# A change to a kernel

A Trainium2 kernel in raw Bass. Each change is traced through the code before it is run; then its result is given, and at the end why.

## The inputs

From the reference program:

~~~python
D_MODEL = 1024
BATCH = 1
SEQ = 512
DEPTH = 2
F32 = jnp.float32
N_MIXERS = 4
N_META = 16
EXPAND = 2
D_INNER = EXPAND * D_MODEL
RMS_EPS = 1e-6
LN_EPS = 1e-5
ROPE_THETA = 10000.0
Q_BLOCK = 128
HY_SHORT = 3
HY_EMB = 33
HY_BANDS = (HY_EMB - 1) // 2
HY_HIDDEN = 64
HY_SHORT_DECAY_PCT = 0.3
HY_LONG_DECAY_PCT = 1.5
HY_DECAY_TARGET = 1e-2
HY_FILTER_EPS = 1e-6
DA_HEAD_DIM = 64
DA_V_DIM = 2 * DA_HEAD_DIM
DA_HEADS = D_INNER // DA_V_DIM
DA_QK = DA_HEADS * 2 * DA_HEAD_DIM
DA_NORM_EPS = 1e-5
GDN_HEAD_DIM = 128
GDN_V_HEADS = D_INNER // GDN_HEAD_DIM
GDN_K_HEADS = GDN_V_HEADS // 2
GDN_QK = GDN_K_HEADS * GDN_HEAD_DIM
GDN_SHORT = 3
GDN_CHUNK = 64
CF_WIDTH = 31
N_A = (DEPTH + 3) // N_MIXERS
N_B = (DEPTH + 2) // N_MIXERS
N_C = (DEPTH + 1) // N_MIXERS
N_D = DEPTH // N_MIXERS
DEPTH_2 = 1
HEAD_DIM = 64
NEG_INF = -1e30
Q_BLOCK_2 = 64
A_HEADS = 8
IDX_HEADS = 8
IDX_DIM = 32
DSA_TOPK_MAX = 256
B_HEADS = 8
B_KV_HEADS = 2
B_GROUP = B_HEADS // B_KV_HEADS
CMP_LEN = 32
def setup_inputs(seed=0):
    out = dict(first_inputs(seed))
    for name, value in second_inputs(seed + 1).items():
        if name != "x":
            out[name + "_2"] = value
    return out
def setup_inputs(seed=0):
    import zlib
    import numpy as np
    out = dict(_drawn_inputs(seed))
    spreads = {}
    factors = {'hy_f_b1': 8.0,
     'hy_f_b2': 6.544,
     'hy_f_b3': 5.294,
     'hy_f_freq': 6.596,
     'da_subln': 3.635,
     'norm_mix_2': 4.785,
     'pe_k_2': 8.0,
     'w1_k_2': 2.672,
     'w2_k_2': 2.895,
     'pe_v_2': 3.696,
     'norm_ffn_2': 2.826,
     'b_group_2': 5.207,
     'b_expert_2': 6.355,
     'norm_final_2': 2.825}
    for name, (base, spread) in spreads.items():
        noise = np.random.default_rng([zlib.crc32(name.encode()), seed]).standard_normal(out[name].shape)
        drawn = base * np.exp(spread * noise) if base else spread * noise
        out[name] = jnp.asarray(drawn.astype(out[name].dtype))
    for name, factor in factors.items():
        out[name] = (out[name] * factor).astype(out[name].dtype)
    return out
~~~

## The kernel

This version passes the check below. Parts that the changes do not touch are left out, as marked.

~~~python
import math
import numpy as np
import concourse.bass as bass
from concourse import mybir
from contextlib import ExitStack
F32 = mybir.dt.float32
F32R = mybir.dt.float32r
I32 = mybir.dt.int32
U32 = mybir.dt.uint32
ALU = mybir.AluOpType
ACT = mybir.ActivationFunctionType
AX = mybir.AxisListType
T = 528
# ... lines 14 to 22 left out
NP, NX = 24, 16
# ... lines 24 to 28 left out
class Signals:
    def __init__(self):
        self.handles, self.counts, self.table = {}, {}, {}
    def mark(self, name, *event):
        return self.step(name, event, 1)
    def land(self, name, *event):
        return self.step(name, event, 16)
    def step(self, name, event, by):
        self.counts[name] = self.counts.get(name, 0) + by
        self.table[name, event] = self.counts[name]
        return self.handles.get(name), by
    def reached(self, name, event):
        if self.handles:
            return self.table[name, event]
        return self.table.get((name, event), 0)
# ... lines 44 to 46 left out
    def wait_ge(self, name, *event):
        self.until(name, self.signals.reached(name, event))
# ... lines 49 to 55 left out
    def then_inc(self, handle, by):
        return self
# ... lines 58 to 67 left out
def hi_part(e, hi, src, scale=1.0):
    return e.activation(hi, src, ACT.Copy, bias=0.0, scale=scale)
def lo_part(e, lo, src, hi):
    return e.tensor_tensor(lo, src, hi.bitcast(F32), ALU.subtract)
# ... lines 72 to 90 left out
def build(nc, stack, I, C, out):
    S = Signals()
    mark, land = S.mark, S.land
# ... lines 94 to 98 left out
    def plan(name, *aps):
        first[name] = len(chunks)
        for ap in aps:
# ... lines 102 to 104 left out
            chunks.append(ap)
# ... lines 106 to 169 left out
    NR, NS = 3, 2
    RING = BASE
    raw = [sb(f"wraw{i}", [128, 2048], F32, RING + 8192 * i) for i in range(NR)]
    whi = [sb(f"whi{i}", [128, 2048], F32R, RING + 8192 * (NR + i)) for i in range(NS)]
    wlo = [sb(f"wlo{i}", [128, 2048], F32R, RING + 8192 * (NR + NS + i)) for i in range(NS)]
    upcoming = {}
# ... lines 176 to 179 left out
    def lo_by(i):
        pool = i % 3 == 0 and i != DAO + 1
        if i == first["w1", "v"]:
            pool = False
        elif first["gate", "a", 2] < i <= first["gate", "b", 3] + 1:
            pool = False
        elif first["vgw"] <= i < first["cmp"]:
            pool = i in (first["ki"], first["ka"]) or i > first["gate", "a", 0]
        return ("w.lo.pool", i) if pool else ("w.lo.vec", i)
    def raw_of(i):
        k, c, _ = chunks[i]
        x = raw[i % NR] if i < EX else ex_raw[(i - EX) % ER]
        return x[:, 0:k * c]
    def landing(i):
        if i < EX:
            return f"w.raw{i % NR}"
        return f"w.gather{(i - EX) % ER}" if gathered(i) else f"w.expert{(i - EX) % ER}"
    DAO = first["dao", 0]
    ASIDE = (first["da", 0, 1], first["da", 0, 2], DAO + 2, first["vgw"], first["qi"], first["ki"], first["ka"])
    aside = []
    def split_of(i):
        k, c, _ = chunks[i]
        x = (whi[i % NS], wlo[i % NS])
        if i in ASIDE:
            x = aside[ASIDE.index(i)]
        return [y[:, 0:k * c] for y in x]
    def parts(i):
        return [y.rearrange("p (k c) -> p k c", k=chunks[i][0]) for y in split_of(i)]
    def unsplit(i):
        return raw_of(i).rearrange("p (k c) -> p k c", k=chunks[i][0])
    def each_chunk(engine, last):
        while upcoming[engine] <= min(last, len(chunks) - 1):
# ... lines 212 to 219 stand in the diff
            mix_over(w)
            if i >= EX + 14:
                w.wait_ge("ro.act", "hnt", 3)
            elif i >= EX + 12:
                w.wait_ge("hnd")
            elif i >= EX + 10:
                w.wait_ge("ro.pe", "logits")
        elif i >= NR:
            w.wait_ge(*lo_by(i - NR))
    def sync_weights(e, w, last):
        for i in each_chunk("sync", last):
# ... lines 231 to 234 left out
            dst = raw_of(i).rearrange("p (k c) -> p k c", k=k)
            for where, src in pieces:
                e.dma_start(where(dst), src).then_inc(*land(landing(i), i))
    def gather_weights(e, w, last):
        for i in each_chunk("gather", last):
# ... lines 240 to 243 left out
            dst = raw_of(i).rearrange("p (k c) -> p k c", k=k)
            e.indirect_dma_start(where(dst), None, src, bass.IndirectOffsetOnAxis(index, 0), bounds_check=src.shape[0] - 1,
                                 oob_is_err=False).then_inc(*land(landing(i), i))
    def scalar_weights(e, w, last):
        for i in each_chunk("scalar", min(last, EX - 1)):
            w.wait_ge(landing(i), i)
            if i >= NS and i not in ASIDE:
                w.wait_ge("w.done", next(x for x in range(i - NS, -1, -NS) if x not in ASIDE))
            if i == first["vgw"]:
                all_split(w)
            elif i == first["qi"]:
                w.wait_ge("w.done", DAO + 2)
            elif i == first["ki"]:
# ... lines 257 to 277 stand in the diff
    HN = at
    hn_h, hn_l = (sb(n, [128, 8, T], F32R, HN + 16896 * i) for i, n in enumerate(("hn_h", "hn_l")))
    at += 2 * 16896
    HT = at
    hT = sb("hT", [128, 8, T], F32, at)
    at += 16896
    ident = sb("ident", [128, 128], F32, at)
# ... lines 285 to 287 left out
    vec = sb("vec", [128, VECN], F32, at + 1536)
# ... lines 289 to 293 left out
    ps = stack.enter_context(nc.psum_tensor("ps", [128, 8, 512], F32))
    bank = [ps[:, i, :] for i in range(8)]
# ... lines 296 to 304 left out
    col, V, VPLACE = 0, {}, []
    for name, ap, n in VROWS:
        if col % 128 + n > 128:
            col = (col // 128 + 1) * 128
        V[name] = vec[:, col:col + n]
        VPLACE.append((ap, col // 128, col % 128, n))
# ... lines 311 to 368 left out
    def scalar_inputs(e, w):
        w.wait_ge("in.pool", "ident")
        hi_part(e, identr[:], ident[:]).then_inc(*mark("in.act", "identr"))
        w.wait_ge("in.pool", "rc")
        act(e, rc[:, 4:5], eps6, ACT.Sqrt).then_inc(*mark("in.act", "table"))
        w.wait_ge("in.act", "table")
# ... lines 375 to 384 left out
            e.tensor_copy(vec[:, 128 * b:128 * b + n], vectors_at(b)).then_inc(*mark("in.vec", "vec"))
    def vector_biases(e, w):
        ts(e, hb, V["b_in"][:, 48:64], 0.5, None, ALU.mult).then_inc(*mark("in.vec", "hb"))
        e.tensor_tensor(mb, V["conv_w1"], V["b_in"][:, 0:48], ALU.mult).then_inc(*mark("in.vec", "mb0"))
        w.wait_ge("in.vec", "mb0")
        e.tensor_tensor(mb, mb, V["conv_b"], ALU.add).then_inc(*mark("in.vec", "mb"))
# ... lines 391 to 426 left out
    def scalar_norm0(e, w):
# ... lines 428 to 432 left out
        for k in range(8):
            w.wait_ge("n0.vec", "scaled", k)
            hi_part(e, halves(hn_h[:, k, :]), scaled_in(k)).then_inc(*mark("n0.act", "hi", k))
    def vector_scaled(e, w, k):
# ... lines 437 to 445 left out
        e.scalar_tensor_tensor(scaled_in(k), halves(hT[:, k, :]), V["pre0"][:, k:k + 1], pairs[3][:, :, 0:264], ALU.mult,
                               ALU.mult).then_inc(*mark("n0.vec", "scaled", k))
    def vector_norm0(e, w):
        vector_scaled(e, w, 0)
        vector_scaled(e, w, 1)
        for k in range(8):
            w.wait_ge("n0.act", "hi", k)
            lo_part(e, halves(hn_l[:, k, :]), scaled_in(k), halves(hn_h[:, k, :])).then_inc(*mark("n0.vec", "lo", k))
# ... lines 454 to 484 left out
    for j in range(8):
        if 2 <= j <= 4:
            HY.append(("net", j - 2, len(HY)))
# ... lines 488 to 507 left out
    def tensor_hyena(e, w):
        for kind, x, step in HY:
# ... lines 510 to 526 left out
            w.wait_ge(*lo_by(n))
# ... lines 528 to 545 left out
    def scalar_hyena(e, w):
        for kind, x, step in HY:
            w.wait_ge("in.vec", "mb")
            if kind == "net":
                w.wait_ge("hy.vec", "angle", x)
                act(e, hid0[:, 0:530], fa[:], ACT.Sin).then_inc(*mark("hy.act", "net", x))
                if x == 2:
                    first_norm_over(w)
                    w.wait_ge("hy.act", "net", 2)
                    for hi, src in hdn_pieces(slice(0, 64)):
                        hi_part(e, hi, src).then_inc(*mark("hy.act", "hdn"))
# ... lines 557 to 559 left out
    def scalar_unit(e, w, x, step):
        last = first["hyo", 0] - 1
# ... lines 562 to 572 left out
        if s < 3:
# ... lines 574 to 578 left out
            act(e, halves(u[:, 1:T + 1]), src, ACT.Identity, bias=V["b_in"][:, q:q + 1]).then_inc(*mark("hy.act", "u", x))
            act(e, halves(cc[:]), src, ACT.Identity, bias=mb[:, q:q + 1],
                scale=V["conv_w1"][:, q:q + 1]).then_inc(*mark("hy.act", "evicted", x))
        else:
# ... lines 583 to 585 left out
            act(e, halves(cc[:]), src, ACT.Identity, bias=V["b_in"][:, 48 + c:49 + c]).then_inc(*mark("hy.act", "evicted", x))
# ... lines 587 to 590 left out
            e.scalar_tensor_tensor(x, y, -c, x, ALU.mult, ALU.add).then_inc(*mark("vec"))
# ... lines 592 to 597 left out
        for kind, x, step in HY:
# ... lines 599 to 614 left out
    def vector_unit(e, w, x):
        j, s, h = x
        c, q = 2 * j + h, 16 * s + 2 * j + h
        if x == (5, 1, 0):
            w.wait_ge("hy.act", "hdn")
            for (hi, src), (lo, _) in zip(hdn_pieces(slice(0, 64)), hdn_pieces(slice(64, 128))):
                lo_part(e, lo, src, hi).then_inc(*mark("hy.vec", "hdn"))
# ... lines 622 to 624 left out
        if s == 3:
            e.scalar_tensor_tensor(cc[:], th[h][:], 1.0, cc[:], ALU.add, ALU.mult).then_inc(*mark("hy.vec", "silu", x))
            w.wait_ge("hy.vec", "silu", x)
            e.scalar_tensor_tensor(gg[:, c, :], gg[:, c, :], 0.5, cc[:], ALU.mult, ALU.mult).then_inc(*mark("hy.vec", "done", x))
# ... lines 629 to 637 left out
    def gpsimd_hyena(e, w):
        last = first["hyo", 0] - 1
# ... lines 640 to 642 left out
        for kind, x, step in HY:
# ... lines 644 to 647 left out
            if x == (6, 0, 0):
                w.wait_ge("hy.act", "net", 2)
                first_norm_over(w)
                for y, part in zip((mats_h, mats_l), C["mats"]):
                    e.dma_start(flat(y[0][:]), part[:, 0:1064]).then_inc(*land("mats0"))
# ... lines 653 to 657 left out
    def sync_hyena(e, w):
        last = first["hyo", 0] - 1
# ... lines 660 to 932 left out
        hi, lo, src = (flh[i], fll[i], fsum[i][:]) if i < 2 else (flx[0:9], flx[0:9], fsum[i][0:9])
        w.wait_ge("cv.act", "fl", c, i)
        lo_part(e, lo[:], src, hi[:]).then_inc(*mark("cv.vec", "fl", c, i))
    def tensor_freq(e, w, c, z, part):
# ... lines 937 to 954 left out
        for slot in range(2):
# ... lines 956 to 959 left out
            for t, ((tiles, left_), kind) in enumerate(terms):
# ... lines 961 to 964 left out
                last = e.matmul(out, lhsT=left_, rhs=x[:, kind, :], start=False, stop=t == len(terms) - 1)
# ... lines 966 to 1040 left out
    def scalar_out(e, w, c, h):
        w.wait_ge("cv.vec" if c == 7 else "cv.pool", "y", c, h)
        hi_part(e, yh[:, 2 * c + h, :], gg[:, 2 * c + h, :]).then_inc(*mark("cv.act", "y", c, h))
# ... lines 1044 to 1054 left out
    def vector_skip(e, w, c, h):
# ... lines 1056 to 1058 left out
        e.scalar_tensor_tensor(v, v, V["skip"][:, ch:ch + 1], y_of(c, h), ALU.mult, ALU.add).then_inc(*mark("cv.vec", "skip", c, h))
# ... lines 1060 to 1067 left out
    def gpsimd_out(e, w, c, h):
# ... lines 1069 to 1071 left out
        lo_part(e, yl[:, ch, :], g, yh[:, ch, :]).then_inc(*mark("cv.pool", "yl", c, h))
# ... lines 1073 to 1198 left out
    def gpsimd_head(e, w):
        w.wait_ge(*lo_by(HEAD - 1))
# ... lines 1201 to 1203 left out
    def gpsimd_conv(e, w):
        w.wait_ge("hy.pool", "vv", (7, 2, 1))
        w.wait_ge("hy.vec", "done", (7, 2, 1))
        w.wait_ge(*lo_by(HEAD - 2))
# ... lines 1208 to 1213 left out
        w.wait_ge(*lo_by(HEAD))
# ... lines 1215 to 1218 left out
        for i in range(1, 3):
            for y, part in zip((mats_h, mats_l), C["mats"]):
                e.dma_start(flat(y[1][:, 2 * i - 2:2 * i]), part[:, 1064 * i:1064 * i + 1064]).then_inc(*land(f"mats{i}"))
# ... lines 1222 to 1255 left out
    A = FREE
# ... lines 1257 to 1279 left out
    def sync_hyo(e, w):
# ... lines 1281 to 1285 left out
        w.wait_ge(*lo_by(first["hyo", 5]))
        w.wait_ge(*lo_by(first["hyo", 7]))
        e.dma_start(cs_t[:], C["rope"][0]).then_inc(*land("rope"))
        e.dma_start(sn_t[:], C["rope"][1]).then_inc(*land("rope"))
        sync_weights(e, w, first["da", 1, 0] + 1)
    def tensor_hyo(e, w):
# ... lines 1292 to 1295 left out
        for m in range(8):
# ... lines 1297 to 1300 left out
            w.wait_ge(*lo_by(n))
# ... lines 1302 to 1331 left out
    def scalar_hyo(e, w):
        scalar_weights(e, w, first["hyo", 1])
        conv_over(w)
        for m in range(8):
# ... lines 1336 to 1340 left out
            if m == 6:
                w.wait_ge("in.pool", "eps")
                act(e, stat[:, 40:41], eps6, ACT.Sqrt).then_inc(*mark("hyo.act", "table"))
# ... lines 1344 to 1346 left out
    def vector_tile(e, w, m, i):
# ... lines 1348 to 1353 left out
        ts(e, oT[:, m, c], out_half(m, i), V["post0"][:, m:m + 1], None, ALU.mult).then_inc(*mark("hyo.vec", "evicted", m, i))
# ... lines 1355 to 1358 left out
    def vector_hyo(e, w):
        conv_over(w)
        for m in range(8):
# ... lines 1362 to 1368 left out
            if m == 3:
# ... lines 1370 to 1373 left out
                ts(e, stat[:, 3:4], V["subln"], 0.5 * (1.0 - LAM_INIT), None, ALU.mult).then_inc(*mark("hyo.vec", "lam1"))
# ... lines 1375 to 1381 left out
    def vector_low(e, w, z, k):
        c = slice(*HALF[z])
        w.wait_ge("n1.act", "hi", z, k)
        e.scalar_tensor_tensor(hn_l[:, k, c], hT[:, k, c], V["pre1"][:, k:k + 1], hn_h[:, k, c].bitcast(F32), ALU.mult,
# ... lines 1386 to 1399 left out
    def scalar_step(e, w, z, k):
        c = slice(*HALF[z])
        w.wait_ge("n1.vec", "h", z, k)
        hi_part(e, hn_h[:, k, c], hT[:, k, c], V["pre1"][:, k:k + 1]).then_inc(*mark("n1.act", "hi", z, k))
        w.wait_ge("w.done", first["hyo", 7])
        act(e, sq8[:, k, c], hT[:, k, c], ACT.Square).then_inc(*mark("n1.act", "sq", z, k))
    og = sb("og", [128, 16, L], F32, A)
    at = A + 32768
    qk_h, qk_l, vt_h, vt_l, zb = [], [], [], [], []
    for i in range(2):
        qk_h.append(sb(f"qk_h{i}", [128, L + T], F32R, at))
        qk_l.append(sb(f"qk_l{i}", [128, L + T], F32R, at + 4160))
        vt_h.append(sb(f"vt_h{i}", [128, 5, 128], F32R, at + 8320))
        vt_l.append(sb(f"vt_l{i}", [128, 5, 128], F32R, at + 10880))
        zb.append(sb(f"zb{i}", [128, L], F32, at + 13440))
# ... lines 1415 to 1426 left out
    at += 2112 + 1024
    assert at <= TOP
    spare = [RING + 8192 * i + 4096 for i in range(7)]
    cs_t, sn_t, qr0, qs0, p1a, p1b, ov = (sb(f"sp{i}", [128, T], F32, s) for i, s in enumerate(spare))
    p1 = [p1a, p1b]
    sc = [ps[:, 2 + 2 * m:4 + 2 * m, :] for m in range(2)]
# ... lines 1433 to 1441 stand in the diff
    values = ov[:, 16:T].rearrange("p (j d) -> p j d", j=4)
    QR, QS = (qr0, qr1), (qs0, qs1)
    def on(engines, *x):
        return ("on", engines, *x)
    DA = [("unit", 0, s, i) for s in range(3) for i in range(2)]
    DA += [("unit", 0, 3, 0), ("norm", 0), ("unit", 0, 3, 1), ("plain", 0, 0), ("plain", 0, 1), ("z", 0, 3, 0), ("rotated", 0, 0), ("silu", 0, 0), ("z", 0, 3, 1),
           ("rotated", 0, 1), ("silu", 0, 1), ("v16", 0), ("turn_v", 0), ("low_v", 0)]
    for h in range(15):
        for i in range(4):
            if i == 1 and h:
                DA.append(("pv", h - 1))
            if h < 15:
                DA.append(("unit", h + 1, i, 0))
# ... lines 1455 to 1468 stand in the diff
                DA.append(("unit", h + 1, i, 1))
            DA.append(("weigh", h, i))
            if i == 3 and h < 15:
# ... lines 1472 to 1478 stand in the diff
                DA.append(("rotated", h + 1, i - 1))
    def of(kind, *heads):
# ... lines 1481 to 1497 stand in the diff
    da_turn = {x: n for n, x in enumerate(x for x in DA_OF["T"] if x[0] in ("turn_v", "turn_p", "normal"))}
    da_turn_at = list(da_turn)
    def unit_free(w, h, s, i):
        if h or s:
            h, s = (h, s - 1) if s else (h - 1, 3)
            w.wait_ge("da.vec" if s == 3 else "da.act", "unit", h, s, i)
    def turn_free(w, x):
        if da_turn[x]:
            was, *of = da_turn_at[da_turn[x] - 1]
            w.wait_ge("da.vec", {"turn_v": "v0", "turn_p": "pT", "normal": "normal"}[was], *of)
# ... lines 1508 to 1511 left out
    def sync_da(e, w):
        for kind, h, *of in DA_OF["S"]:
            if kind != "unit":
# ... lines 1515 to 1517 left out
            if s < 2 and i == 1:
                width = unit_at(s, i)[0]
                w.wait_ge("da.act", "unit", h, s, 1)
                if h:
                    w.wait_ge("da.vec", "turned", h - 1, s)
# ... lines 1523 to 1526 left out
    def tensor_first(e, w, s, i, k):
# ... lines 1528 to 1530 left out
        w.wait_ge(*lo_by(n))
        w.wait_ge("n1.vec", "lo", i, k)
        t = mm3(e, first_bank(s, i)[:, 0:half], (wh[:, k, :], wl[:, k, :]), (hn_h[:, k, a:a + half], hn_l[:, k, a:a + half]), k == 0, k == 7)
        if k == 7:
            t.then_inc(*(mark("w.done", n) if i else mark("da.pe", "unit", 0, s)))
# ... lines 1536 to 1558 left out
    def tensor_da(e, w):
        tensor_first_head(e, w)
        for x in DA_OF["T"]:
# ... lines 1562 to 1565 left out
            elif kind == "unit" and (h or of[0] == 3):
# ... lines 1567 to 1571 left out
                w.wait_ge(*lo_by(n))
# ... lines 1573 to 1580 left out
                else:
                    t.then_inc(*mark("da.pe", "unit", h, s))
            elif kind == "v16":
                w.wait_ge("da.act", "unit", h, 2, 1)
# ... lines 1585 to 1588 left out
            elif kind == "turn_v":
                w.wait_ge("da.act", "unit", h, 2, 1)
# ... lines 1591 to 1596 left out
            elif kind == "scores":
                i, = of
                w.wait_ge("da.vec", "qk", h, 0)
                w.wait_ge("da.vec", "qk", h, 1)
# ... lines 1601 to 1603 left out
                qk = (qk_h[b], qk_l[b])
                for y in range(2):
                    ks = slice(L + 264 * y, L + 264 * y + 264)
                    for l, r in ((0, 0), (0, 1), (1, 0)):
                        for m in range(2):
                            c = slice(64 * m, 64 * m + 64)
                            t = e.matmul(sc[m][:, y, 0:264], lhsT=qk[l][c, q], rhs=qk[r][c, ks], start=(l + r == 0), stop=(l == 1))
                            if y and l:
                                t.then_inc(*mark("da.pe", "scores", h, i, m))
            elif kind == "turn_p":
# ... lines 1614 to 1625 left out
                e.transpose(mbank[0:16, c], p[:, 0:16], ident[:]).then_inc(*mark("da.pe", "p16", h, i))
            elif kind == "pv":
# ... lines 1628 to 1635 left out
                t.then_inc(*mark("da.pe", "pv", h))
            elif kind == "mean_sq":
                w.wait_ge("da.act", "sq", h)
                for j in range(4):
                    t = e.matmul(mbank[:, 384 + j:385 + j], lhsT=sq[b][:, 128 * j:128 * j + 128], rhs=ones[:, 0:1], start=True, stop=True)
                t.then_inc(*mark("da.pe", "ms", h))
# ... lines 1642 to 1647 stand in the diff
            elif kind == "part":
                tensor_part(e, w, of[0], h)
    def dao_bank(m):
        return bank[m % 6]
    def tensor_part(e, w, m, k):
        n = first["dao", m]
# ... lines 1654 to 1665 stand in the diff
            t.then_inc(*mark("w.done", n))
    def tensor_normal(e, w, h, b):
        w.wait_ge("da.vec", "rms", h // 4)
        for j in range(4):
            t = e.matmul(b[:, 128 * j:128 * j + 128], lhsT=ms[:, 4 * h + j:4 * h + j + 1].broadcast_to([128, 128]), rhs=ident[:], start=True, stop=True)
        t.then_inc(*mark("da.pe", "normal", h))
    def vector_normal(e, w, h, b):
        w.wait_ge("da.pe", "normal", h)
        w.wait_ge("da.vec", "og", h)
        e.tensor_tensor(og[:, h, :], og[:, h, :], b, ALU.mult).then_inc(*mark("da.vec", "normal", h))
    def scalar_first(e, w, s, i):
# ... lines 1677 to 1680 left out
        else:
            w.wait_ge("da.pe", "unit", 0, s)
        act(e, (QR[0], QR[1], ov)[s][:, sl], first_bank(s, i)[:, 0:half], ACT.Copy,
            scale=0.125 if s == 0 else 1.0).then_inc(*mark("da.act", "unit", 0, s, i))
    def scalar_first_head(e, w):
# ... lines 1686 to 1700 left out
            scalar_first(e, w, s, 1)
        scalar_weights(e, w, first["da", 1, 0])
        w.wait_ge("n1.pe", "sum")
        act(e, rt2, bank[6][:, 304:309], ACT.Sqrt, bias=eps6, scale=1.0 / D).then_inc(*mark("n1.act", "sqrt"))
        act(e, stat[:, 41:42], eps6, ACT.Exp).then_inc(*mark("n1.act", "table"))
        for z in range(2):
# ... lines 1707 to 1712 stand in the diff
            b = h % 2
            if kind == "z" or kind == "unit" and h:
                s, i = of
                n = first["da", h, s]
                width, half, a = unit_at(s, i)
                sl = slice(half * i, half * i + half)
                src = pbank[i][:, 0:half]
                scalar_weights(e, w, min(n + 1, first["dao", 0] - 1))
                if s == 3:
                    w.wait_ge("da.vec", "unit", h, s, i)
                elif i:
                    w.wait_ge("w.done", n)
                else:
                    w.wait_ge("da.pe", "unit", h, s)
                if s < 2:
                    if h:
                        w.wait_ge("da.vec", "qk", h - 1, s)
                    act(e, QR[s][:, sl], src, ACT.Copy, scale=0.125 if s == 0 else 1.0).then_inc(*mark("da.act", "unit", h, s, i))
                elif s == 2:
# ... lines 1732 to 1734 left out
                    act(e, ov[:, sl], src, ACT.Copy).then_inc(*mark("da.act", "unit", h, s, i))
                else:
                    if h or i:
                        w.wait_ge("da.vec", "silu", *((h, 0) if i else (h - 1, 1)))
                    act(e, tz[:], zb[b][:, sl], ACT.Tanh, scale=0.5).then_inc(*mark("da.act", "unit", h, s, i))
            elif kind == "rotated":
# ... lines 1741 to 1743 left out
                w.wait_ge("da.vec", "turned", h, s)
                if h >= 2:
                    w.wait_ge("da.pe", "scores", h - 2, 3, 1)
                hi_part(e, qk_h[b][:, d], QR[s][:, 0:width]).then_inc(*mark("da.act", "qk", h, s))
            elif kind == "turn_v":
                w.wait_ge("da.vec", "v0", h)
                if h >= 2:
                    w.wait_ge("da.pe", "pv", h - 2)
                hi_part(e, vt_h[b][:, 0:4, :], values).then_inc(*mark("da.act", "v", h))
            elif kind == "v16":
# ... lines 1754 to 1756 left out
                if h >= 2:
                    w.wait_ge("da.pe", "pv", h - 2)
                hi_part(e, vM[b][0:16], mbank[0:16, 384:512], rt2[0:16, 0:1]).then_inc(*mark("da.act", "v16", h))
            elif kind == "scores":
# ... lines 1761 to 1768 left out
            elif kind == "weigh":
# ... lines 1770 to 1774 left out
            elif kind == "turn_p":
# ... lines 1776 to 1778 left out
                if h:
                    w.wait_ge("da.pe", "pv", h - 1)
                hi_part(e, pT_h[:, :, c], tbank.rearrange("p (j q) -> p j q", j=4)).then_inc(*mark("da.act", "pT", h, i))
                if i == 3:
                    w.wait_ge("da.pe", "p16", h, 3)
                    if h == 0:
                        w.wait_ge("da.pool", "gaps")
                    hi_part(e, pM[0:16], mbank[0:16, :]).then_inc(*mark("da.act", "pM", h))
            elif kind == "pv":
                w.wait_ge("da.pe", "pv", h)
                act(e, og[:, h, :], mbank, ACT.Copy).then_inc(*mark("da.act", "og", h))
                if h >= 2:
                    w.wait_ge("da.pe", "ms", h - 2)
# ... lines 1792 to 1797 stand in the diff
                w.wait_ge("da.vec", "normal", h)
                w.wait_ge("w.done", DAO - 1)
                hi_part(e, ogh[:, h, :], og[:, h, :]).then_inc(*mark("dao.act", "hi", h))
            elif kind == "mean_sq" and h % 4 == 3:
                c = ms[:, 4 * h - 12:4 * h + 4]
                w.wait_ge("da.vec", "ms", h)
                act(e, c, c, ACT.Sqrt, bias=eps5, scale=1.0 / 128).then_inc(*mark("da.act", "rms", h // 4))
    def vector_da(e, w):
# ... lines 1806 to 1822 left out
        for kind, h, *of in DA_OF["V"]:
            b = h % 2
            if kind == "z" or kind == "unit" and h:
# ... lines 1826 to 1828 left out
                if s == 3:
# ... lines 1830 to 1832 left out
                    else:
                        w.wait_ge("da.pe", "unit", h, s)
                    w.wait_ge("n1.act", "r", 0)
                    w.wait_ge("n1.act", "r", 1)
                    e.tensor_tensor(zb[b][:, sl], pbank[i][:, 0:256], rrb[:, 16 + 256 * i:272 + 256 * i], ALU.mult).then_inc(*mark("da.vec", "unit", h, s, i))
            elif kind == "silu":
                i, = of
                sl = slice(256 * i, 256 * i + 256)
                w.wait_ge("da.act", "unit", h, 3, i)
                e.scalar_tensor_tensor(zb[b][:, sl], tz[:], 1.0, zb[b][:, sl], ALU.add, ALU.mult).then_inc(*mark("da.vec", "silu", h, i))
            elif kind == "plain":
                s, = of
                width = L if s == 0 else T
                w.wait_ge("da.pool", "rope", h, s)
                e.tensor_tensor(QR[s][:, 0:width], QR[s][:, 0:width], QS[s][:, 0:width], ALU.add).then_inc(*mark("da.vec", "first", s))
            elif kind == "rotated":
# ... lines 1849 to 1851 left out
                w.wait_ge("da.pool", "rope", h, s)
                if h == 0:
# ... lines 1854 to 1856 left out
                    e.tensor_tensor(QR[s][:, 0:width], QR[s][:, 0:width], rrb[:, T - width:T], ALU.mult).then_inc(*mark("da.vec", "turned", h, s))
                else:
                    e.tensor_tensor(QR[s][:, 0:width], QR[s][:, 0:width], QS[s][:, 0:width], ALU.add).then_inc(*mark("da.vec", "turned", h, s))
                w.wait_ge("da.act", "qk", h, s)
                lo_part(e, qk_l[b][:, d], QR[s][:, 0:width], qk_h[b][:, d]).then_inc(*mark("da.vec", "qk", h, s))
# ... lines 1862 to 1865 left out
            elif kind == "low_v":
                w.wait_ge("da.act", "v", h)
                lo_part(e, vt_l[b][:, 0:4, :], values, vt_h[b][:, 0:4, :]).then_inc(*mark("da.vec", "v", h))
                if h == 0 and s == 1:
                    for t in (cs_t, sn_t):
                        e.tensor_tensor(t[:], t[:], rrb[:], ALU.mult).then_inc(*mark("n1.vec", "rope"))
# ... lines 1872 to 1875 left out
            elif kind == "scores":
# ... lines 1877 to 1880 left out
                if h or i >= 2:
                    w.wait_ge("da.pe", "p16", *((h, i - 2) if i >= 2 else (h - 1, i + 2)))
                for m in range(2):
                    w.wait_ge("da.pe", "scores", h, i, m)
                    e.tensor_reduce(mx[:, m:m + 1], sc[m][:, :, 0:264], AX.XY, ALU.max, negate=True).then_inc(*mark("da.vec", "max", h, i, m))
            elif kind == "weigh":
# ... lines 1887 to 1893 left out
            elif kind == "weighed":
# ... lines 1895 to 1899 left out
            elif kind == "turn_p":
# ... lines 1901 to 1903 left out
                lo_part(e, pT_l[:, :, c], tbank.rearrange("p (j q) -> p j q", j=4), pT_h[:, :, c]).then_inc(*mark("da.vec", "pT", h, i))
                if i == 3:
                    w.wait_ge("da.act", "pM", h)
                    lo_part(e, pM[32:48], mbank[0:16, :], pM[0:16]).then_inc(*mark("da.vec", "pM", h))
            elif kind == "pv":
                w.wait_ge("da.act", "og", h)
                w.wait_ge("da.vec", "silu", h, 1)
                e.scalar_tensor_tensor(og[:, h, :], og[:, h, :], stat[:, 3:4], zb[b][:], ALU.mult, ALU.mult).then_inc(*mark("da.vec", "og", h))
            elif kind == "mean_sq":
                w.wait_ge("da.pe", "ms", h)
                e.tensor_copy(ms[:, 4 * h:4 * h + 4], mbank[:, 384:388]).then_inc(*mark("da.vec", "ms", h))
                if h % 4 == 3:
                    c = ms[:, 4 * h - 12:4 * h + 4]
                    w.wait_ge("da.act", "rms", h // 4)
                    e.reciprocal(c, c).then_inc(*mark("da.vec", "rms", h // 4))
            elif kind == "normal":
                vector_normal(e, w, h, tbank)
            elif kind == "last":
# ... lines 1922 to 1927 stand in the diff
                elif h < 7:
                    w.wait_ge("da.pe", "pv", 14)
                elif h < 11:
                    w.wait_ge("da.pe", "scores", 15, 3, 1)
                else:
                    w.wait_ge("da.pe", "pv", 15)
                w.wait_ge("dao.act", "hi", h)
                lo_part(e, ogl[:, h, :], og[:, h, :], ogh[:, h, :]).then_inc(*mark("dao.vec", "lo", h))
    def gpsimd_da(e, w):
        w.wait_ge("n1.act", "r", 0)
        for x in (*vM, pM[:]):
            e.memset(x.bitcast(F32), 0.0).then_inc(*mark("da.pool", "gaps"))
        w.own("da.pool")
        for kind, h, *of in DA_OF["G"]:
# ... lines 1942 to 1947 left out
            elif kind == "turn_p" and of[0] == 3:
# ... lines 1949 to 1953 left out
            if kind == "unit":
                s, i = of
                lo_weights(e, w, "pool", min(first["da", h, s] + 1, first["dao", 0] - 1))
                if s < 2 and i == 1:
                    width = unit_at(s, i)[0]
                    c = slice(T - width, T)
                    w.wait_ge("rope")
                    if h:
                        w.wait_ge("n1.vec", "rope")
                    w.wait_ge(f"swap{s}", h)
                    e.tensor_tensor(QR[s][:, 0:width], QR[s][:, 0:width], cs_t[:, c], ALU.mult).then_inc(*mark("da.pool", "rope", h, s))
                    e.tensor_tensor(QS[s][:, 0:width], QS[s][:, 0:width], sn_t[:, c], ALU.mult).then_inc(*mark("da.pool", "rope", h, s))
# ... lines 1966 to 1972 left out
    aside.append([sb("aside3h", [128, 768], F32R, A + 92160), sb("aside3l", [128, 768], F32R, A + 29184)])
    aside.append(aside[2])
    aside.append([sb(f"aside4{x}", [128, 1024], F32R, A + 83968 + 4096 * j) for j, x in enumerate("hl")])
    swaps = sb("swaps", [128, 2, 128], F32, A + 24576 + 3392)
    aside.append([sb("aside5h", [128, 1024], F32R, A + 61952), sb("aside5l", [128, 1024], F32R, A + 40960)])
# ... lines 1978 to 2006 left out
    def tensor_dao(e, w):
# ... lines 2008 to 2012 left out
        w.wait_ge(*lo_by(n))
# ... lines 2014 to 2038 left out
    def scalar_dao(e, w):
        all_split(w)
        for m in range(8):
            scalar_weights(e, w, weights_beside(m))
            if m == 5:
                act(e, st2[:, 8:9], eps6, ACT.Sqrt).then_inc(*mark("dao.act", "table"))
# ... lines 2045 to 2049 left out
    def vector_dao_tile(e, w, m, i=None):
# ... lines 2051 to 2056 left out
        ts(e, oT2[:, m, c], dao_out(m, i), V["post1"][:, m:m + 1], None, ALU.mult).then_inc(*mark("dao.vec", "evicted", *tile(m, i)))
# ... lines 2058 to 2067 left out
                e.tensor_copy(pf[:], pi[:]).then_inc(*mark("vec"))
# ... lines 2069 to 2089 left out
    def gpsimd_dao(e, w):
# ... lines 2091 to 2099 left out
        for m in range(8):
            lo_weights(e, w, "pool", weights_beside(m))
            if m in (1, 3):
                w.wait_ge("dao.act", "sin", m)
                ts(e, tabs[:, m, :], tabs[:, m, :], frq[:, m:m + 1], None, ALU.mult).then_inc(*mark("dao.pool", "table", m))
    def tables_there(w):
        w.wait_ge("dao.act", "sin", 2)
        w.wait_ge("dao.pool", "table", 1)
        w.wait_ge("dao.pool", "table", 3)
# ... lines 2109 to 2128 left out
    assert B + 51200 <= TOP
# ... lines 2130 to 2179 left out
    def left(w, x):
        if x == 0:
            w.wait_ge("px.act", "left", 0)
        elif x < 9:
            w.wait_ge("px.vec", "turned", PX[x][2])
# ... lines 2185 to 2196 left out
    def tensor_project_part(e, w, x, k, z=None):
# ... lines 2198 to 2201 left out
        w.wait_ge(*lo_by(n))
# ... lines 2203 to 2241 left out
    def vector_parts(e, w, rot):
        x = rotated_at[rot]
        hi, lo, tab, scale, _ = ROT[rot]
# ... lines 2245 to 2247 left out
        else:
            w.wait_ge("n2.vec", "table", tab + 1)
# ... lines 2250 to 2261 left out
    def scalar_project(e, w, x):
# ... lines 2263 to 2268 left out
        elif x > 9 and rot is not None and ROT[rot][4]:
            left(w, x)
            hi_part(e, ROT[rot][4][0], turning(rot)[0][:]).then_inc(*mark("px.act", "plain", rot))
    def scalar_rotated(e, w, rot):
# ... lines 2273 to 2280 left out
        hi_part(e, ROT[rot][0], src).then_inc(*mark("px.act", "turned", rot))
# ... lines 2282 to 2311 left out
    def vector_project(e, w, x):
# ... lines 2313 to 2323 left out
        elif x in values_at:
            e.tensor_tensor(vraw[x][:], b, rr2[:], ALU.mult).then_inc(*mark("px.vec", "left", x))
        else:
            r = turning(rot)[0]
            if rot >= 10:
                w.wait_ge("px.vec", "turned", rot - 2)
# ... lines 2330 to 2335 left out
        hi, lo = ROT[rot][0:2]
# ... lines 2337 to 2536 left out
                    e.scalar_tensor_tensor(tabs_r[:, t, :], tabs[:, t, :], 1.0, rr2[:], ALU.mult, ALU.mult).then_inc(*mark("n2.vec", "table", t))
# ... lines 2538 to 2634 left out
    def quarter(x, m):
        return x[:, 512 * m:512 * m + 512]
# ... lines 2637 to 2745 left out
    def weighed(w, n, r):
# ... lines 2747 to 2775 left out
        to, of = place_of(n, 0)
# ... lines 2777 to 2780 left out
        to, of = place_of(n, 1)
        w.wait_ge("at.pe", "turned", n, 1)
        place_free(w, n)
        e.tensor_copy(to, of).then_inc(*mark("at.vec", "turned", n))
# ... lines 2785 to 3428 left out
    def vector_router(e, w):
# ... lines 3430 to 3485 left out
        earlier, up_to = scan[1][:, 15:47], scan[1][:, 16:48]
# ... lines 3487 to 3526 left out
        table = bank[6][:, 0:2 * NP]
# ... lines 3528 to 3607 left out
        e.scalar_tensor_tensor(s, s, 1.0, b[:, 0:256], ALU.add, ALU.mult).then_inc(*mark("mo.vec", "silu", n))
# ... lines 3609 to 3825 left out
        upcoming.update(sync=0, gather=0, scalar=0, vec=0, pool=0, choose=0)
    begin()
    for engine in (sync, scalar, vector, gpsimd, tensor):
        engine(Dry(), Waits(Dry(), S))
    for name in S.counts:
        S.handles[name] = stack.enter_context(nc.semaphore("s_" + name.replace(".", "_")))
# ... lines 3832 to 3854 left out
    lo, hi = math.log(1e-2) / 1.5, math.log(1e-2) / 0.3
    deltas = np.abs(np.linspace(lo, hi, E, dtype=np.float32))
    decay = np.exp(-t * deltas[None, :]).astype(np.float32)
    both = np.zeros((2, 265, E), np.float32)
    both[0] = decay[0:265]
# ... lines 3860 to 3939 left out
    arrays, I, C = {}, {}, {}
# ... lines 3941 to 3943 left out
        I[name] = nc.dram_tensor("in_" + name, a.shape, mybir.dt.from_np(a.dtype), kind="ExternalInput").ap()
# ... lines 3945 to 3952 left out
~~~

## The check

Each version is built for the chip and then run in the instruction-level simulator with its race detector on. The run must end, and the outputs must be finite and agree with the reference within bounds. A version can fail by a data race, a semaphore race, a deadlock, NaN or inf, wrong values, a read of memory that it has not written, or a refusal by the build. The simulator fills memory that was never written with NaN and refuses most reads of bytes that still belong to an earlier tile.

## Change 1, to the kernel above

~~~diff
--- before.py
+++ after.py
@@ -212,8 +212,10 @@
             upcoming[engine] += 1
             yield upcoming[engine] - 1
     def raw_free(w, i):
-        if DAO <= i < DAO + NR:
-            rotations_over(w)
+        if i == DAO:
+            w.wait_ge("da.vec", "qk", 15, 0)
+        elif DAO < i < DAO + NR:
+            w.wait_ge("da.pool", "rope", 15, 1)
         if i >= EX + ER:
             w.wait_ge("w.done", i - ER)
         elif i >= EX + NR:
@@ -257,21 +259,13 @@
                 w.wait_ge("dao.act", "sin", 3)
             elif i == first["ka"]:
                 w.wait_ge("w.done", DAO + 7)
-            if i == DAO:
-                rotations_over(w)
-            elif i == DAO + 1:
-                w.wait_ge("da.vec", "p", 14, 2)
-            elif i == DAO + 2:
+            if i == DAO + 2:
                 w.wait_ge("da.pe", "pv", 15)
             hi_part(e, split_of(i)[0], raw_of(i)).then_inc(*mark("w.hi", i))
     def lo_weights(e, w, engine, last):
         for i in each_chunk(engine, min(last, EX - 1)):
             if lo_by(i)[0] == f"w.lo.{engine}":
                 w.wait_ge("w.hi", i)
-                if i == DAO:
-                    w.wait_ge("da.vec", "p", 14, 3)
-                elif i == DAO + 1:
-                    w.wait_ge("da.vec", "v", 15)
                 hi, lo = split_of(i)
                 lo_part(e, lo, raw_of(i), hi).then_inc(*mark(*lo_by(i)))
     at = RING + 8192 * 7
@@ -1433,9 +1427,7 @@
     tbank, mbank, pbank = bank[6], bank[7], [bank[0], bank[1]]
     def p1_of(h, i):
         return p1[i % 2] if h < 15 else (qr1, qs1)[i % 2]
-    def rotations_over(w):
-        w.wait_ge("da.vec", "qk", 15, 0)
-        w.wait_ge("da.vec", "qk", 15, 1)
+    assert DAO % NR == 2 and DAO % NS == 0
     aside.append([sb(f"aside2{x}", [128, 2048], F32R, A + 67584 + 8192 * j) for j, x in enumerate("hl")])
     ogh = sb("ogh", [128, 16, L], F32R, HN)
     ogl = sb("ogl", [128, 16, L], F32R, A + 32768)
@@ -1455,14 +1447,14 @@
             if i:
                 DA.append(("turn_p", h, i - 1))
             elif h:
-                DA.append(on("AG", "turn_p", h - 1, 3))
+                DA.append(("turn_p", h - 1, 3))
             if i == 2 and h:
                 DA.append(("mean_sq", h - 1))
             if i == 3 and h < 15:
                 DA.append(("v16", h + 1))
+            if i == 3 and h == 14:
+                DA += [("hi_q", DAO, 0), ("hi_q", DAO, 1)]
             DA.append(("scores", h, i))
-            if i == 0 and h:
-                DA.append(on("TV", "turn_p", h - 1, 3))
             if i == 3 and h < 15:
                 DA.append(("silu", h + 1, 0))
             if h < 15:
@@ -1472,7 +1464,7 @@
                 DA.append(("turn_v", h + 1))
             DA.append(("weighed", h, i))
             if i == 3 and h < 15:
-                DA += [("low_v", h + 1), ("silu", h + 1, 1)]
+                DA += [("low_v", h + 1), ("silu", h + 1, 1)] if h < 14 else [("lo_q", DAO, 0), ("lo_q", DAO, 1)]
             if i == 2 and h > 4:
                 DA.append(("normal", h - 5))
             if i in (1, 2) and h < 15:
@@ -1481,17 +1473,23 @@
         return [(kind, h) for h in heads]
     def parts_of(*heads):
         return [("part", k, m) for k in heads for m in range(2)]
-    DA += [("hi_w", DAO), ("turn_p", 14, 3), ("scores", 15, 0), ("lo_w", DAO), ("weigh", 15, 0), *of("og_hi", 0, 1), ("hi_w", DAO + 1), ("weighed", 15, 0),
-           *of("og_lo", 0, 1)]
-    DA += [("pv", 14), ("turn_p", 15, 0), ("scores", 15, 1), ("part", 0, 0), ("part", 1, 0), ("lo_w", DAO + 1), ("weigh", 15, 1), *of("og_hi", 2, 3, 4),
-           ("weighed", 15, 1), *of("og_lo", 2, 3)]
-    DA += [("turn_p", 15, 1), ("mean_sq", 14), ("scores", 15, 2), ("part", 0, 1), ("part", 1, 1), *parts_of(2, 3), *of("og_lo", 4), ("weigh", 15, 2),
-           *of("og_hi", 5, 6), ("weighed", 15, 2), *of("og_lo", 5, 6), ("normal", 10), ("normal", 11)]
-    DA += [("turn_p", 15, 2), ("scores", 15, 3), *parts_of(4, 5, 6), ("weigh", 15, 3), ("table", 15), *of("og_hi", 7, 8), ("weighed", 15, 3),
-           *of("og_lo", 7, 8)]
-    DA += [("turn_p", 15, 3), *of("og_hi", 9, 10, 11), *of("og_lo", 9, 10), *parts_of(7), ("pv", 15), *parts_of(8), *of("og_lo", 11), ("mean_sq", 15),
-           ("hi_w", DAO + 2), *parts_of(9, 10), ("last", 12), ("last", 13), ("og_hi", 12), ("og_lo", 12), *parts_of(11), ("last", 14), ("og_hi", 13), ("og_lo", 13),
-           ("last", 15), ("og_hi", 14), ("og_lo", 14), ("og_hi", 15), ("og_lo", 15), ("lo_w", DAO + 2), *parts_of(12, 13, 14, 15)]
+    def quarters(kind, n, *m):
+        return [(kind, n, x) for x in m]
+    DA += [("scores", 15, 0), on("V", "weigh", 15, 0), ("turn_p", 14, 3), on("A", "weigh", 15, 0), on("T", "beside", 10),
+           *quarters("hi_q", DAO + 1, 0), *of("og_hi", 0), ("weighed", 15, 0)]
+    DA += [("scores", 15, 1), on("V", "beside", 10), ("weigh", 15, 1), *of("og_lo", 0), ("weighed", 15, 1), on("TA", "pv", 14)]
+    DA += [("turn_p", 15, 0), ("scores", 15, 2), *of("og_hi", 1), *of("og_lo", 1), on("V", "weigh", 15, 2), ("turn_p", 15, 1), on("A", "weigh", 15, 2),
+           on("T", "beside", 11), *of("og_hi", 2, 3), ("weighed", 15, 2)]
+    DA += [("scores", 15, 3), ("part", 0, 0), ("part", 1, 0), on("T", "mean_sq", 14), on("T", "turn_p", 15, 2), on("V", "beside", 11),
+           *quarters("lo_q", DAO + 1, 0), on("V", "mean_sq", 14), *of("og_lo", 2), on("V", "weigh", 15, 3), on("VAG", "turn_p", 15, 2), on("A", "weigh", 15, 3),
+           on("A", "table", 15), *of("og_hi", 4), ("part", 0, 1), ("part", 1, 1), *parts_of(2), *of("og_lo", 3), ("weighed", 15, 3), ("silu", 15, 1), ("low_v", 15)]
+    DA += [("turn_p", 15, 3), *parts_of(3), *of("og_hi", 5, 6), *quarters("hi_q", DAO + 1, 1), *quarters("hi_q", DAO, 2), *of("og_lo", 4),
+           *quarters("lo_q", DAO + 1, 1), *of("og_lo", 5), on("V", "pv", 14), ("pv", 15), *of("og_hi", 7, 8), *quarters("hi_q", DAO + 1, 2, 3),
+           *quarters("hi_q", DAO, 3), *of("og_hi", 9, 10, 11), *parts_of(4, 5), on("T", "mean_sq", 15), *of("og_lo", 6), on("V", "mean_sq", 15),
+           *of("og_lo", 7), on("A", "mean_sq", 15), *quarters("lo_q", DAO, 2), *quarters("lo_q", DAO + 1, 2), *of("og_lo", 8), ("hi_w", DAO + 2), *parts_of(6, 7, 8),
+           ("last", 12), ("last", 13), *of("og_lo", 9, 10, 11), *quarters("lo_q", DAO, 3), *quarters("lo_q", DAO + 1, 3), ("og_hi", 12), ("og_lo", 12),
+           *parts_of(9, 10), ("last", 14), ("og_hi", 13), ("og_lo", 13), ("last", 15), ("og_hi", 14), ("og_lo", 14), ("og_hi", 15), ("og_lo", 15),
+           ("lo_w", DAO + 2), *parts_of(11, 12, 13, 14, 15)]
     def order_of(engine):
         return [x[2:] if x[0] == "on" else x for x in DA if x[0] != "on" or engine in x[1]]
     DA_OF = {engine: order_of(engine) for engine in "TVAGS"}
@@ -1642,6 +1640,9 @@
             elif kind == "normal":
                 turn_free(w, x)
                 tensor_normal(e, w, h, tbank)
+            elif kind == "beside":
+                w.wait_ge("da.vec", "unit", 15, 3, h % 2)
+                tensor_normal(e, w, h, bank[h % 2])
             elif kind == "last":
                 w.wait_ge("da.act", "exp", 15, 3, 1)
                 tensor_normal(e, w, h, bank[2 + h % 4])
@@ -1654,12 +1655,12 @@
         wh, wl = parts(n)
         if k == 0:
             if m < 2:
-                w.wait_ge("da.vec", "unit", 15, 3, m)
+                w.wait_ge("da.vec", "normal", 10 + m)
             elif m < 6:
                 w.wait_ge("da.vec", "normal", 12 + (m + 2) % 4)
             else:
                 w.wait_ge("dao.vec", "evicted", m - 6)
-        w.wait_ge(*lo_by(n))
+        w.wait_ge(*(("w.lo.vec", n, k // 4) if m < 2 and k < 12 else lo_by(n)))
         w.wait_ge("dao.vec", "lo", k)
         t = mm3(e, dao_bank(m), (wh[:, k, :], wl[:, k, :]), (ogh[:, k, :], ogl[:, k, :]), k == 0, k == 15)
         if k == 15:
@@ -1707,6 +1708,28 @@
             a, b = HALF[z]
             w.wait_ge("n1.pe", "r", z)
             act(e, rrb[:, a:b], bank[7 - z][:, 0:b - a], ACT.Copy).then_inc(*mark("n1.act", "r", z))
+    def scalar_split(e, w, n, m):
+        if m == 0:
+            assert upcoming["scalar"] == n
+            upcoming["scalar"] += 1
+            w.wait_ge(landing(n), n)
+            w.wait_ge("w.done", n - NS)
+        elif m == 2 and n == DAO:
+            w.wait_ge("da.vec", "turned", 15, 0)
+        elif m == 2:
+            w.wait_ge("da.vec", "p", 14, 2)
+        hi_part(e, quarter(split_of(n)[0], m), quarter(raw_of(n), m)).then_inc(*mark("w.hi", n, m))
+    def vector_split(e, w, n, m):
+        if m == 0:
+            assert upcoming["vec"] == n
+            upcoming["vec"] += 1
+        elif m == 2 and n == DAO:
+            w.wait_ge("da.vec", "p", 14, 3)
+        elif m == 2:
+            w.wait_ge("da.vec", "v", 15)
+        w.wait_ge("w.hi", n, m)
+        hi, lo = split_of(n)
+        lo_part(e, quarter(lo, m), quarter(raw_of(n), m), quarter(hi, m)).then_inc(*(mark("w.lo.vec", n, m) if m < 3 else mark(*lo_by(n))))
     def scalar_da(e, w):
         scalar_first_head(e, w)
         for kind, h, *of in DA_OF["A"]:
@@ -1792,6 +1815,8 @@
                 act(e, sq[b][:, 0:L], mbank, ACT.Square).then_inc(*mark("da.act", "sq", h))
             elif kind == "hi_w":
                 scalar_weights(e, w, h)
+            elif kind == "hi_q":
+                scalar_split(e, w, h, *of)
             elif kind == "table":
                 act(e, stat[:, 40:41], eps6, ACT.Sqrt).then_inc(*mark("da.act", "table"))
             elif kind == "og_hi":
@@ -1922,6 +1947,10 @@
                 vector_normal(e, w, h, bank[2 + h % 4])
             elif kind == "lo_w":
                 lo_weights(e, w, "vec", h)
+            elif kind == "lo_q":
+                vector_split(e, w, h, *of)
+            elif kind == "beside":
+                vector_normal(e, w, h, bank[h % 2])
             elif kind == "og_lo":
                 if h < 4:
                     w.wait_ge("da.pe", "scores", 14, 3, 1)
~~~

### Trace

1. Hunks in order.
   - `raw_free`: the ring DMA for `DAO` waits on `qk 15,0`, and those for `DAO+1` and `DAO+2` on pool `rope 15,1`.
   - `scalar_weights`/`lo_weights`: the special waits for `DAO` and `DAO+1` go.
   - `rotations_over` is replaced by an assert.
   - The DA list: `turn_p h-1,3` moves before `scores h,0` on T and V. Quarter splits, `beside 10/11` and a new tail order appear.
   - `tensor_da`: `beside` uses bank[0] and bank[1]. `tensor_part` waits on `normal 10+m` and per-quarter `w.lo.vec`.
   - `scalar_split` and `vector_split` are new, with dispatch lines on A and V.

2. Ring geometry. `spare[i] = RING + 8192*i + 4096` puts cs_t in raw0, sn_t in raw1, qr0 in raw2, qs0 in whi0, p1a in whi1, p1b in wlo0 and ov in wlo1. Each is 528 columns, at columns 1024..1551 of its slot. Quarters 0 and 1 (columns 0..1023) are clear of them; quarter 2 and the first 16 columns of quarter 3 are not. The assert values put `DAO` on raw2/whi0/wlo0, `DAO+1` on raw0/whi1/wlo1 and `DAO+2` on raw1. The removed waits agree: `p 14,2` guarded p1a for `DAO+1`, and `p 14,3` guarded p1b for `DAO`.

3. Are the shorter DMA waits enough? `DAO` overwrites qr0. Its last reader is the V `lo_part` marked `qk 15,0`, which waited for A's hi. `DAO+1` overwrites cs_t and `DAO+2` sn_t. Both are last read by gpsimd's two multiplies marked `rope 15,1`, and `reached` gives the second count. The previous chunk is covered by `w.wait_ge(*lo_by(i - NR))`, since lo follows hi. Could sync stop before issuing the swap that `rope 15,1` needs? The old wait on `qk 15,1` needed the same swap, so the old order already put these chunks after it.

4. Split targets. `hi_q DAO,0` waits `w.done DAO-2` and `DAO+1,0` waits `w.done DAO-1`, the former owners of whi0/wlo0 and whi1/wlo1. At m=2, hi of `DAO` waits `turned 15,0`, the last read of qs0. Hi of `DAO+1` waits `p 14,2`; lo of `DAO` waits `p 14,3`; lo of `DAO+1` waits `v 15`. In both engine orders quarter 3 follows quarter 2, so its 16 columns are covered too.

5. Counters. A's last unit calls stop at `first["dao",0]-1`, so `upcoming["scalar"] == DAO` after `unit 15,3,0`, which stands before `hi_q DAO,0`. Then it becomes DAO+1, DAO+2, and `hi_w DAO+2` continues. V reaches `lo_q DAO,0` after both `unit 15,3` entries; its call is among the omitted lines, so its assert is not proved here. `lo_by`: DAO%3 is 2 and `DAO+1` is excluded, so both are `w.lo.vec`. Quarter 3 marks `lo_by(n)`. V's lo marks run D0, D1, E0, E1, D2, E2, D3, E3 on one FIFO engine (D = `DAO`, E = `DAO+1`), so each count names one completed prefix.

6. `tensor_part`. k covers columns 128k..128k+127; k=0 is in quarter 0, k=7 in quarter 1, k=11 in quarter 2, and k=12..15 wait for the whole. This matches `k // 4`. T needs og_lo k as well. Every V entry that T's parts need stands before any V entry that waits on a later T entry: og_lo 0,1 before `scores 15,3`; og_lo 4,5 and E1 before V's `pv 15`; D2, E2, og_lo 8 before `last 12`; og_lo 9..11, D3, E3 before `last 14`.

7. Banks 0 and 1. `beside 10` writes bank 0 after V `unit 15,3,0`, and `beside 11` bank 1 after `unit 15,3,1`. A's reads of those banks (`unit 15,2`) precede the T matmuls that replaced them. Part k=0 waits `normal 10` and `normal 11`. `da_turn` leaves `beside` out, which is right as tbank is not touched. T's `beside 10` precedes `scores 15,1`, and V's follows V's `scores 15,1`: no circle. Banks 2..5 keep the `exp 15,3,1` and `normal 12..15` guards.

8. ogl overlay. ogl[h] starts at A+32768+2048h. Head buffers there are qk_h0 0..4160, qk_l0 to 8320, vt_h0 to 10880, vt_l0 to 13440, zb0 to 15488. V's `pv 14`, which reads zb0, has moved late. Does og_lo overwrite zb0 first? og_lo 5 ends at 12288; og_lo 6 (12288..14336) is the first to touch zb0, and V has `pv 14` before it. The `pv 14` T wait covers vt buffers. og_lo 7 needs `scores 15,3,1` for the following qk. It closes by a narrow placement.

9. Late `silu 15,1` and `low_v 15`. Only `pv 15`, `lo_q DAO+1,2` and T's `pv 15` need them, and V runs both before `turn_p 15,3`. tz has no later writer. `mean_sq 14` on V precedes V's `pv 14`, but A squares mbank itself, so the statistic does not use the scaled og. rms group 3 is formed after `ms 15`, and A's sqrt waits it.

10. mbank (bank 7). In the loop, V's ms read precedes V's `weighed h,2`, and T's `turn_p h,2` needs that p. Now `weighed 15,2` precedes V `mean_sq 14`, while T runs `mean_sq 14` directly before `turn_p 15,2`, which transposes into `mbank[0:16, c]`. The Trainium skill's PSUM page says two engines on one bank and quadrant collide. Is there an explicit `ms` wait in T's `turn_p`? Those lines are left out. The V order permits such a wait, as `mean_sq 14` stands before V's `turn_p 15,2`. This stays open, not a shown fault.

11. Moved `turn_p h-1,3`. T needs p of `h-1,3`, already made by V; V needs A's pT and pM, and A has that entry before `scores h,0` as well. `turn_free` refers to `v0 h` from the previous round. The tail: V `weigh 15,2` before `turn_p 15,1` while A has the reverse; T's `turn_p 15,1` depends on V's `pT 15,0`, already past. No cycle appears.

12. Weighing. Overlays, quarter indices, bank hand-over and queue orders close on printed lines. The riskiest new access is og_lo 6 over zb0, closed by V's `("pv", 14)` placed before `og_lo 6`; the remaining doubt is bank 7 between `ms 14` and `p16 15,2`. The forecast is a pass, with a race as the alternative.

Verdict before the run: it passes the check (chance of passing: 70 in 100).

### Result

The version failed with a data race.

~~~text
PsumBankConflict: PSUM bank conflict (core 0): PE WRITE(ps) and the earlier DVE READ(ps) both use PSUM bank 7, partitions 0-31, and nothing orders them: the earlier instruction is DVE instruction #1349 and engine PE is only synchronized with DVE instructions through #1344.
Prior Instruction I-7110 : DVE TensorCopy wait:S[s_da_pe]>=390 out=[dt.float32@ms_173_set+56:[[64, 128], [1, 4]]] in=[dt.float32@ps_set+3968:[[4096, 128], [1, 4]]]  update:S[s_da_vec]++1
Current Instruction I-21515 :  PE Matmult out=[dt.float32@ps_set+3840:[[4096, 16], [1, 128]]] in=[dt.float32@ident_60_set:[[128, 128], [1, 128]], dt.float32@p00_171_set:[[528, 128], [1, 16]]] start_tensor_calc=True stop_tensor_calc=True is_transpose=True tile_size=(128, 32) tile_position=(0, 0)  update:S[s_da_pe]++1
~~~

## Trying a fix

Step 10: offset 3968 is column 384 of `mbank`, which V's `mean_sq` 14 copies to `ms` column 56 as DVE #1349. Offset 3840 is column 256, PE's `p16 15,2`, ordered only through #1344. T must wait for `ms 14` before that transpose.

~~~diff
--- before.py
+++ after.py
@@ -1622,4 +1622,6 @@
                 if i == 3 and h < 15:
                     w.wait_ge("da.vec", "v16", h + 1)
+                if h and i == 2:
+                    w.wait_ge("da.vec", "ms", h - 1)
                 e.transpose(mbank[0:16, c], p[:, 0:16], ident[:]).then_inc(*mark("da.pe", "p16", h, i))
             elif kind == "pv":
~~~

The wait orders the copy before the transpose. V reaches `mean_sq` 14 using only T's `scores 15,3`, `beside` 11 and `ms 14`, all earlier on T, so no circle forms. In earlier heads the copy already precedes `weighed h,2`. After `mean_sq` 15, the `last` normals wait for `rms` 3, which follows that copy. No new mark shifts a count. The remaining risk is a later fault hidden by this stop, in the overlays or left-out waits. Chance of passing: 83 in 100.

The patched version failed with a data race.

~~~text
RaceCondition: Single-core race (core 0)
WRITE(ogl_188) without proper synchronization with prior op READ(zb0_162) which is DVE instruction #1363, but this WRITE is only synchronized with DVE instructions through #1359.
Prior Instruction I-7135 : DVE TensorScalarPtr out=[dt.float32@og_157_set+7168:[[8192, 128], [1, 512]]] in=[dt.float32@og_157_set+7168:[[8192, 128], [1, 512]], dt.float32@stat_151_set+3:[[64, 128], [1, 1]], dt.float32@zb0_162_set:[[512, 128], [1, 512]]] op0=AluOpType.mult reverse0=False op1=AluOpType.mult reverse1=False apply_transpose=False is_tensor_scalar_addr=False is_scalar_tensor_tensor=True is_tensor_tensor_scan=False negate_second_output=False  update:S[s_da_vec]++1
[cut]
~~~

### A second try, on top of the first

The bank 7 message is gone; its stop had hidden a second fault. DVE #1363 is V's `pv` 14: it writes `og` from byte offset 7168·4, head 14, and reads `zb0`. Change 1 moved it after `og_lo` 5. `pv` 15 follows, then `og_lo` 6. `ogl[6]` spans bytes 12288 to 14336 past A+32768, and `zb0` spans 13440 to 15488, so `og_lo` 6 is the likely WRITE; the cut hides its line. Its printed waits are for PE `pv` 14 and A's `hi` 6, neither of which covers #1363, and vector order alone did not satisfy the detector: it is synchronized only through #1359. Step 8 found the overlap but trusted placement. The write needs an explicit wait for `og` 14. Waiting in `og_lo` keeps the new order. `zb1` needs none: `last` 15 waits for `og` 15 before `og_lo` 14.

~~~diff
--- before.py
+++ after.py
@@ -1955,4 +1955,6 @@
                 vector_normal(e, w, h, bank[h % 2])
             elif kind == "og_lo":
+                if h >= 6:
+                    w.wait_ge("da.vec", "og", 14)
                 if h < 4:
                     w.wait_ge("da.pe", "scores", 14, 3, 1)
~~~

V issues `pv` 14 before every `og_lo` from 6 on, so the wait counts an increment already queued and cannot circle. It covers both `ogl[6]` and `ogl[7]` over `zb0`. The buffers of head 15 are guarded by `scores` 15, `pv` 15 and the wait for `og` 15 in `last` 15. No mark is added and no count moves. A further same-engine overlay, resting on left-out addresses, remains the main risk. Chance of passing: 78 in 100.

The patched version passed the check.

The pass confirms both waits together, in the simulator only; it was not run on a chip. The bank 7 wait is a cure: it rules out an overlap the bank forbids. The `og` 14 wait lets V's late `pv` 14 stand and satisfies the detector; harm without it is unshown. "using only T's" is false: V also needs A's `w.hi`. The remarks on `zb1` and head 15's buffers guess at left-out addresses.

## Why change 1 failed

The rule for bank 7 is in the Trainium skill's PSUM page: a TensorE write and a VectorE read of one bank and quadrant at once raise `PSUM_COLLISION`, disjoint columns included. Before the change ("mean_sq", 14) stood before ("weighed", 15, 2) on V, so T's wait for p also covered the copy. On the chip, an overlap of the two would raise that error, and the read could return wrong data (not run).

The second rule is the detector's: queue order on V did not by itself order a write of `ogl` after V's own earlier read of `zb0`. Before the change V's `pv 14` stood before `weighed 15,1`. V's `turn_p 15,1` waits for a transpose that needs that p, so the order came back to V through T before `og_lo 6`. With `pv 14` after V's `turn_p 15,3`, no later wait carried it back in time.

The trace in hindsight. Step 10 found the exact pair and left it open with "The V order permits such a wait". That a wait would be possible does not show that one exists, yet step 12 forecast a pass. The printed lists show that the old order made any wait on the copy needless, and that the change reversed that and added none. Of the printed waits, `turn_free` for `turn_p 15,2` asks only for `pT 15,1`, which V makes before the copy too. The open doubt deserved first rank in step 12.

Step 8 closed `og_lo 6` over zb0 by queue placement alone, and step 12 repeated it. The run after the first try refused that placement; the patched version keeps it and adds the wait for `og` 14. The byte figures in step 8 and the lo order in step 5 recount correctly.

To carry over. When a reorder moves an entry on one engine, list for each PSUM bank and quadrant the last access, read or write, on another engine before every access, and check that what the later access waits for is still produced after the earlier one, even where the columns are disjoint. Do the same for reused SBUF bytes on one engine: ask which wait carries the order, not only which entry comes first.
